# Gated delta-rule layer, then stick-breaking attention layer, with norms and residual

A Trainium2 kernel in raw Bass, and a series of changes to it. Each change is traced through the code, then its result is given.

The kernel runs two layers over 1024 tokens, first a gated delta rule and then stick-breaking attention, eight heads each. While the engines work on head h, PE also runs the 192 projection products of the next head: four weight blocks of two halves, 24 products to a half, with the halves alternating between `psum[:, 0]` and `psum[:, 1]`. Each compute engine holds a `Fill` that releases its share of this work (PE the products, ScalarE and Pool the weight splits, DVE or ScalarE the copies out of PSUM) up to product positions built from the gap tables. Counting semaphores order everything: product 24e waits in `proj_taken` until half e-2 has been copied out, and a block's first product waits for `lo_done`. Each engine's program order is fixed, so a fill placed before a wait must not need what lies behind that wait.

## The inputs

The reference program's inputs, by name, type and shape:

~~~text
x: float32 [1, 1024, 1024]
norm_w: float32 [2, 1024]
a_w_in: float32 [1, 1024, 4112]
a_conv_w: float32 [1, 4, 3072]
a_a_log: float32 [1, 8]
a_dt_bias: float32 [1, 8]
a_o_norm: float32 [1, 128]
a_w_out: float32 [1, 1024, 1024]
b_w_in: float32 [1, 1024, 4096]
b_w_out: float32 [1, 1024, 1024]
final_norm_w: float32 [1024]
~~~

## The kernel

This version passes the check below. Parts that the changes do not touch are left out, as marked.

~~~python
from contextlib import ExitStack
from math import log
import concourse.bass as bass
from concourse import mybir
ALU = mybir.AluOpType
ACT = mybir.ActivationFunctionType
F32 = mybir.dt.float32
F32R = mybir.dt.float32r
P = 128
D = 1024
T = 1024
KB = D // P
NC = T // P
H = 8
HALF = 512
MMS = 3 * KB
EPS = 1e-6
LEVELS = 7
BIG = 1e30
LN_EXP = "natural_log_exp_and_others"
PREP_GAPS = (34, 8, 12, 8, 10)
INV_GAPS = (2, 2, 2) * 5 + (2, 4)
REC_GAPS = (3, 4, 3) * 7 + (3, 4, 4)
B_GAPS = (18, 20)
ATT_GAPS = (20, 2, 7, 5, 3, 2, 9, 4, 3, 2, 8, 4, 3, 2, 8, 4, 3, 2, 7, 0, 3, 2, 6, 0, 3, 2, 6, 0, 3, 2, 6, 0)
class Signal:
    def __init__(self, handle, per, credit=0):
        self.handle, self.per, self.credit = handle, per, credit
    def wait(self, eng, rnd, n):
        eng.wait_ge(self.handle, (rnd + self.credit) * self.per + n)
def build(nc, x, norm_w, a_w_in, a_conv_w, a_a_log, a_dt_bias, a_o_norm, a_w_out,
          b_w_in, b_w_out, final_norm_w, out):
    V, A, G, PE = nc.vector, nc.scalar, nc.gpsimd, nc.tensor
    resid = nc.dram_tensor("resid", (2, KB, P, T), F32).ap()
    x_v = x.rearrange("a (n p) d -> (a p) n d", p=P)
    out_v = out.rearrange("a (n p) d -> n (a p) d", p=P)
    wa_v = a_w_in[0].rearrange("(k p) n -> p k n", p=P)
# ... lines 38 to 40 left out
    with ExitStack() as ctx:
        def sb(name, shape, dt=F32, stack=ctx):
            return stack.enter_context(nc.sbuf_tensor(name, shape, dt))
        def sem(name):
            return ctx.enter_context(nc.semaphore(name))
        psum = ctx.enter_context(nc.psum_tensor("psum", [P, 8, HALF], F32))
# ... lines 47 to 60 left out
        NORM_COL, ONORM_COL = 96, 120
# ... lines 62 to 72 left out
        def sd(name, shape):
            return sb(name, shape, stack=delta_mem)
        upto = sd("upto", [P, P])
        after = sd("after", [P, P])
        level = sd("level", [P, LEVELS, P])
        graw = sd("graw", [P, H, NC])
        gates = sd("gates", [P, H, 4, NC])
# ... lines 80 to 102 left out
        def flat(t):
            return t[:, :, :].rearrange("p a b -> p (a b)")
        def flat4(t):
            return t[:, :, :, :].rearrange("p a b c -> p (a b c)")
# ... lines 107 to 109 left out
        def part(t, half):
            return t[:, half * HALF:(half + 1) * HALF]
        def o_sq(half):
            return part(flat4(Lb), half)
        def o_rs(half):
            return part(flat4(inv), half)
        def o_nrm(half):
            return part(flat(dec), half)
        delta_mem.close()
        attn_mem = ExitStack()
        def sa(name, shape):
            return sb(name, shape, stack=attn_mem)
# ... lines 122 to 131 left out
        def sig(name, per, credit=0):
            return Signal(sem(name), per, credit)
# ... lines 134 to 170 left out
        tok_done = sig("tok_done", 4)
        lb_done = [sig(f"lb_done{g}", LEVELS) for g in range(2)]
        t0_done = [sig(f"t0_done{g}", 1) for g in range(2)]
        inv_mm = [sig(f"inv_mm{g}", 18) for g in range(2)]
# ... lines 175 to 206 left out
        av_ready = sig("av_ready", 12)
        bo_done = sig("bo_done", 2, 1)
        block = ctx.enter_context(nc.Block())
        engines = 5
        def arrive(eng):
            eng.drain().then_inc(phase, 1)
        def all_arrived(eng, n):
            eng.wait_ge(phase, engines * n)
        OUT_A, IN_B, OUT_B = H, H + 2, 2 * H + 2
        LAST = 4 * (OUT_B + 2)
        GATES = (-1, 3)
        B_COLS = (0, D, 3 * D, 2 * D)
        def number(q, b):
            return q * 4 + (b + 1)
        def load_w(eng, q, b, src):
            if not (isinstance(q, int) and number(q, b) < 2):
                eng.wait_ge(lo_done, number(q, b) - 1)
            eng.dma_start(w_raw[:, b % 2], src).then_inc(w_in[b % 2], 16)
# ... lines 225 to 229 left out
        def split_lo(q, b):
            G.wait_ge(hi_done, number(q, b) + 1)
            G.tensor_tensor(w_lo[:, b % 2], w_raw[:, b % 2], w_hi[:, b % 2].bitcast(F32),
                            ALU.subtract).then_inc(lo_done, 1)
        def products(q, b, first, last, u_round=None, by_k=False, frees=False):
            for m in range(first, last):
                if by_k:
                    k, half, part = m // 6, m % 6 // 3, m % 3
                else:
                    half, k, part = m // MMS, m % MMS // 3, m % 3
                if m == 0:
                    PE.wait_ge(lo_done, number(q, b) + 1)
                if k == 0 and part == 0 and not (isinstance(q, int) and number(q, b) * 2 + half < 2):
                    PE.wait_ge(proj_taken, number(q, b) * 2 + (half - 1))
                if u_round is not None and half == 0 and part == 0:
                    PE.wait_ge(u_lo_done, KB * u_round + k + 1)
                mm = PE.matmul(psum[:, half], (w_hi, w_hi, w_lo)[part][:, b % 2, k],
                               (u_hi, u_lo, u_hi)[part][:, k, half * HALF:(half + 1) * HALF],
                               start=k == 0 and part == 0, stop=k == KB - 1 and part == 2)
                if k == KB - 1 and part == 2:
                    mm.then_inc(proj_ready, 1)
                elif frees and half == 1 and part == 2:
                    mm.then_inc(u_free, 1)
        def project(q, first, last):
            for b in range(4):
                lo, hi = max(first - 2 * MMS * b, 0), min(last - 2 * MMS * b, 2 * MMS)
                if lo < hi:
                    products(q, b, lo, hi)
        class Fill:
            def __init__(self, run, unit):
                self.run, self.unit, self.done = run, unit, 0
            def to(self, products_before):
                while self.run is not None and self.done + self.unit <= products_before:
                    self.run(self.done // self.unit)
                    self.done += self.unit
        QUAD = 4 * 2 * MMS
        def positions(start, gaps):
            return [start + sum(gaps[:n]) for n in range(len(gaps) + 1)]
        AT_SUMS, AT_ARGS, AT_GRAM, AT_TOK, AT_T0, *_ = positions(PREP_GAPS[0], PREP_GAPS[1:])
        AT_INV = positions(AT_T0, INV_GAPS)[1:]
        AT_REC = positions(AT_INV[-1], REC_GAPS)
        TAP_INV = {l: (l - 1,) for l in range(1, LEVELS)}
        TAP_REC = {0: (6,), 1: (7,), 4: (8,), 5: (9,), 7: (10,), 8: (11,)}
        AT_VT, AT_SC1 = B_GAPS[0], B_GAPS[0] + B_GAPS[1]
        ATT = positions(AT_SC1, ATT_GAPS)[1:]
        ATT_SC, ATT_TR, ATT_AV, ATT_AV1 = (ATT[n::4] for n in range(4))
        Q_BLOCKS = list(range(NC - 1, -1, -1))
        GROUPS = [(s, g) for s in range(NC) for g in range((Q_BLOCKS[s] + 4) // 4)]
        def half_of(tensor, half):
            return tensor[:, 4 * half:4 * half + 4, :]
        def bank(n, blocks=4):
            return psum[:, n, 0:blocks * P].rearrange("p (a b) -> p a b", a=blocks)
        def banks(n):
            return psum[:, n:n + 2, :].rearrange("p a b -> p (a b)")
        gate_bank = banks(2).rearrange("p (n c) -> p n c", n=NC)
        CONSTS_A = 8 + 3 * LEVELS
        GATE_RAW = 5
        @block.sync
        def _(sp):
# ... lines 289 to 319 left out
            for cb in range(KB):
# ... lines 321 to 324 left out
                if n < KB:
                    load_w(sp, OUT_A, n, wao_v[:, :, n * P:(n + 1) * P])
                else:
                    load_w(sp, IN_B, n - KB, wb_v[:, :, B_COLS[n - KB]:B_COLS[n - KB] + P])
                if cb >= 1:
# ... lines 330 to 359 left out
        def _(pool):
            def select(view, base, channel, pattern, op, fill, n):
                pool.wait_ge(consts, n)
                G.affine_select(out=view, in_=view, compare_op=op, fill=fill, base=base,
                                pattern=pattern, channel_multiplier=channel).then_inc(consts, 1)
# ... lines 365 to 386 left out
            n += 2
            for l in range(LEVELS):
                size = 1 << l
                view = level[:, l, :].rearrange("p (a b c) -> p a b c", b=2, c=size)
# ... lines 391 to 396 left out
            def decay_sums(h):
                log_decay = graw[:, h, :].unsqueeze(2).broadcast_to((P, NC, P)) if isinstance(h, int) else \
                    graw[:, bass.ds(h, 1), :].rearrange("p a n -> p (a n)").unsqueeze(2).broadcast_to((P, NC, P))
                if not isinstance(h, int) or h > 0:
# ... lines 401 to 404 left out
            def head(h, follow):
                fill = Fill(None if not follow else lambda e: e % 2 == 1 and split_next(e // 2), MMS)
                def split_next(b):
                    nb = b + 2
                    split_lo(h + (1 + nb // 4), nb % 4)
                def level_mask(l, g):
                    if l == 0:
                        gram_done.wait(pool, h, 4 if g else 2)
                    else:
                        inv_mm[g].wait(pool, h, 1 if l == 1 else 3 * (l - 1) - 1)
                        if l == 1:
                            t0_done[g].wait(pool, h, 1)
                    G.tensor_tensor(Lb[:, g], half_of(dec, g),
                                    level[:, l:l + 1, :].broadcast_to((P, 4, P)), ALU.mult
                                    ).then_inc(lb_done[g].handle, 1)
                fill.to(AT_ARGS)
                dec_ready.wait(pool, h, 2)
                G.tensor_tensor(decT[:, :, :], decT[:, :, :],
                                upto[:, :].unsqueeze(1).broadcast_to((P, NC, P)), ALU.mult
                                ).then_inc(dec_mask.handle, 1)
                cur_done.wait(pool, h, 1)
                G.tensor_tensor(dec[:, :, :], dec[:, :, :],
                                cur[:, 0, :].unsqueeze(2).broadcast_to((P, NC, P)), ALU.mult
                                ).then_inc(dec_mask.handle, 1)
                fill.to(AT_TOK)
                for g in range(2):
                    level_mask(0, g)
                for l in range(1, LEVELS):
                    fill.to(AT_T0 if l < 3 else AT_INV[3 * l - 7])
                    for g in range(2):
                        level_mask(l, g)
                for n in range(NC):
                    fill.to(AT_REC[3 * n + 1])
                    if n == 1 and follow:
                        decay_sums(h + 1)
                fill.to(QUAD)
            split_lo(0, 1)
            split_lo(0, 2)
            pool.wait_ge(gate_dve, GATE_RAW)
            decay_sums(0)
            for b in range(1, 4):
# ... lines 446 to 466 left out
            def scale_gate(h):
                pool.wait_ge(proj_taken, number(h + IN_B, 2) * 2 + 2)
                G.tensor_tensor(b_raw[:, 2], b_raw[:, 2], rsb[:, :], ALU.mult).then_inc(gn_done.handle, 1)
# ... lines 470 to 479 left out
        def _(act):
            def square(rnd, cb):
                if cb >= 3:
                    acc_done.wait(act, rnd, cb - 2)
                A.activation(acc[:, :] if cb == 0 else sq[:, cb % 2], xT[:, cb, :], ACT.Square
                             ).then_inc(sq_done.handle, 1)
            def u_upper(rnd, cb):
                col = NORM_COL + KB * rnd + cb
                A.activation(u_hi[:, cb, :], xT[:, cb, :], ACT.Copy, scale=cols[:, col:col + 1]
                             ).then_inc(u_hi_done, 1)
# ... lines 490 to 494 left out
            def output_upper(q, k):
                if k == 0:
                    act.wait_ge(proj_ready, number(q, 0) * 2)
                A.activation(u_hi[:, k, :], o_all[:, k, :], ACT.Copy).then_inc(u_hi_done, 1)
            def take(q, b, half, dst):
                act.wait_ge(proj_ready, number(q, b) * 2 + (half + 1))
                A.activation(dst, psum[:, half], ACT.Copy).then_inc(proj_taken, 1)
            A.preload_act_table_set(LN_EXP)
            def transposed(cb):
                if cb % 2 == 0:
# ... lines 505 to 508 left out
                    act.wait_ge(xt_act, cb + 2)
                else:
                    act.wait_ge(xt_dve, cb + 1)
            act.wait_ge(cols_done, 1)
# ... lines 513 to 527 left out
            def split_a(nh, e):
                if e % 2 == 1:
                    split_hi(nh + (e // 2 + 2) // 4, (e // 2 + 2) % 4)
            def silu_a(nh):
                first = isinstance(nh, int) and nh == 0
                convs.wait(act, nh, 8)
                for n, s in enumerate((1, 0)):
                    A.activation(conv[:, s], conv[:, s], ACT.Silu).then_inc(silus.handle, 1)
                if not first:
                    vn_ready.wait(act, nh - 1, 8)
                for n, s in enumerate((1, 0)):
                    silus.wait(act, nh, n + 1)
                    A.activation(sq_kq[n], conv[:, s], ACT.Square).then_inc(sq_ready.handle, 1)
                convs.wait(act, nh, 12)
                A.activation(conv[:, 2], conv[:, 2], ACT.Silu).then_inc(silus.handle, 1)
                if not first:
                    og_done.wait(act, nh - 1, 2)
                act.wait_ge(proj_taken, number(nh, 3) * 2 + 2)
                A.activation(z_s[:, :], raw[:, 1, 3:], ACT.Silu).then_inc(silus.handle, 1)
                A.preload_act_table_set(LN_EXP)
# ... lines 548 to 566 left out
            def head(h, follow):
                fill = Fill(None if not follow else lambda e: split_a(h + 1, e), MMS)
                fill.to(AT_SUMS)
                for n in range(2):
                    sums_ready.wait(act, h, n + 1)
                    A.activation(rs_kq[n], banks(2 + 2 * n), ACT.Ln, bias=eps_d[:, 0:1]).then_inc(ln_done.handle, 1)
                for n in range(2):
                    ln_done.wait(act, h, n + 1)
                    A.activation(rs_kq[n], rs_kq[n], ACT.Exp, scale=-0.5,
                                 bias=(0.0, q_scale[:, 0:1])[n]).then_inc(rs_ready.handle, 1)
                fill.to(AT_ARGS)
                for n, (dst, bk) in enumerate(((flat(decT), 6), (flat(dec), 2), (eg, 4))):
                    args_ready.wait(act, h, n + 1)
                    A.activation(dst, banks(bk), ACT.Exp).then_inc(dec_ready.handle, 1)
                fill.to(AT_T0)
                for g in range(2):
                    inv_mm[g].wait(act, h, 1)
                    A.activation(half_of(invT, g), bank(2 + 2 * g), ACT.Copy).then_inc(inv_ev[g].handle, 1)
                for l in range(1, LEVELS):
                    fill.to(AT_T0 if l == 1 else AT_INV[3 * l - 4])
                    for g in range(2):
                        inv_mm[g].wait(act, h, 3 * l - 1)
                        A.activation(Xs[:, g], bank(2 + 2 * g), ACT.Copy).then_inc(inv_ev[g].handle, 1)
                    if l < LEVELS - 1:
                        fill.to(AT_INV[3 * l - 3])
                        for g in range(2):
                            inv_mm[g].wait(act, h, 3 * l + 1)
                            A.activation(inv[:, g], bank(2 + 2 * g), ACT.Copy).then_inc(inv_ev[g].handle, 1)
                    if not follow:
                        output_upper(OUT_A, l - 1)
                for n in range(NC):
                    fill.to(AT_REC[3 * n + 1])
                    vn_ready.wait(act, h, n + 1)
                    A.activation(v_new[:, :], psum[:, 3, 0:P], ACT.Copy).then_inc(vn_done.handle, 1)
                    if n % 4 == 3:
                        o_ready.wait(act, h, n // 4 + 1)
                        A.activation(o_sq(n // 4), psum[:, 4 + n // 4], ACT.Square).then_inc(osq_done.handle, 1)
                    if n == 0 and not follow:
                        output_upper(OUT_A, LEVELS - 1)
                    if n in (5, NC - 1):
                        half = n // 4 if n == NC - 1 else 0
                        osum_ready.wait(act, h, half + 1)
                        A.activation(o_rs(half), psum[:, 7], ACT.Ln, bias=eps_d[:, 0:1], scale=1.0 / P
                                     ).then_inc(oln_done.handle, 1)
                        oln_done.wait(act, h, half + 1)
                        A.activation(o_rs(half), o_rs(half), ACT.Exp, scale=-0.5).then_inc(ors_ready.handle, 1)
                fill.to(QUAD)
                if follow:
                    silu_a(h + 1)
            with act.Fori(0, H - 1) as h:
                head(h, True)
            head(H - 1, False)
            arrive(act)
            all_arrived(act, 2)
            output_upper(OUT_A, H - 1)
            def out_block(cb):
                act.wait_ge(proj_taken, number(OUT_A, cb) * 2 + 2)
                split_hi(OUT_A + (cb + 2) // 4 if cb + 2 < KB else IN_B, (cb + 2) % 4)
                if cb == KB - 1:
                    u_upper(1, cb)
# ... lines 627 to 636 left out
            def take_b(nh, e):
                b, half = e // 2, e % 2
                if half == 0 and not (isinstance(nh, int) and nh == 0):
                    if b < 2:
                        bqk_done.wait(act, nh - 1, b + 1)
                    elif b == 2:
                        bg_done.wait(act, nh - 1, 1)
                    else:
                        vt_ready.wait(act, nh - 1, 2)
                take(nh + IN_B, b, half, b_raw[:, b, half * HALF:(half + 1) * HALF])
# ... lines 647 to 650 left out
            def attend(h, follow):
                fill = Fill(None if not follow else lambda e: take_b(h + 1, e), MMS)
                gn_done.wait(act, h, 1)
                bo_done.wait(act, h - 1, 2)
                A.activation(b_g[:, :], b_raw[:, 2], ACT.Silu).then_inc(bg_done.handle, 1)
                A.preload_act_table_set(LN_EXP)
                def softplus(s):
                    w, slot, bk = (Q_BLOCKS[s] + 1) * P, s % 2, 2 + 2 * (s % 2)
                    mask_done.wait(act, h, s + 1)
                    A.activation(soft[:, slot, 0:w], banks(bk)[:, 0:w], ACT.Abs).then_inc(soft_a.handle, 1)
                    soft_a.wait(act, h, s + 1)
                    A.activation(soft[:, slot, 0:w], soft[:, slot, 0:w], ACT.Exp, scale=-1.0).then_inc(soft_b.handle, 1)
                    soft_b.wait(act, h, s + 1)
                    A.activation(soft[:, slot, 0:w], soft[:, slot, 0:w], ACT.Ln, bias=1.0).then_inc(soft_c.handle, 1)
                fill.to(AT_SC1)
                softplus(0)
                for s in range(NC):
                    if s + 1 < NC:
                        softplus(s + 1)
                    w, slot = (Q_BLOCKS[s] + 1) * P, s % 2
                    arg_done.wait(act, h, s + 1)
                    A.activation(stick[:, slot, 0:w], stick[:, slot, 0:w], ACT.Exp).then_inc(a_done.handle, 1)
                    if not follow and s < H - 1:
                        output_upper(OUT_B, s)
                    fill.to(ATT_TR[s])
                fill.to(QUAD)
            with act.Fori(0, H - 1) as h:
                attend(h, True)
            attend(H - 1, False)
            arrive(act)
            all_arrived(act, 4)
            output_upper(OUT_B, H - 1)
            for cb in range(KB - 2):
                act.wait_ge(proj_taken, number(OUT_B, cb) * 2 + 2)
                split_hi(OUT_B + (cb + 2) // 4, (cb + 2) % 4)
            for n in range(NC):
                act.wait_ge(fin_ready, n + 1)
# ... lines 688 to 697 left out
        def _(dve):
# ... lines 699 to 708 left out
            def rms_by_tokens(rnd):
                dve.wait_ge(rst_ready, rnd + 1)
                V.tensor_copy(rs_tok[:, :], psum[:, 5, 0:NC]).then_inc(rst_done, 1)
# ... lines 712 to 731 left out
            def by_head(t):
                return t.rearrange("p n h -> p h n")
# ... lines 734 to 760 left out
            def conv_tap(nh, tap_no):
                first = isinstance(nh, int) and nh == 0
                s, w = tap_no // 4, tap_no % 4
                if tap_no == 0:
                    w_src = taps[:, :, :, 0] if first else \
                        taps[:, :, :, bass.ds(nh, 1)].rearrange("p w s a -> p w (s a)")
                    V.tensor_copy(curw[:, :, :], w_src).then_inc(curw_done.handle, 1)
# ... lines 768 to 771 left out
                if w == 0:
# ... lines 773 to 775 left out
                    V.tensor_scalar(conv[:, s], tap, curw[:, w, s:s + 1], None, ALU.mult
                                    ).then_inc(convs.handle, 1)
                else:
                    convs.wait(dve, nh, tap_no)
                    V.scalar_tensor_tensor(out=conv[:, s], in0=tap, scalar=curw[:, w, s:s + 1],
                                           in1=conv[:, s], op0=ALU.mult, op1=ALU.add
                                           ).then_inc(convs.handle, 1)
            def take_a(nh, e):
                b, half = e // 2, e % 2
                if half == 0:
                    if b < 2 and not (isinstance(nh, int) and nh == 0):
                        if b == 0:
                            convs.wait(dve, nh - 1, 12)
                        else:
                            silus.wait(dve, nh - 1, 4)
                    if b >= 2:
# ... lines 792 to 802 left out
            def head(h, follow):
                fill = Fill(None if not follow else lambda e: take_a(h + 1, e), MMS)
                def taps_at(stops, n):
                    for tap_no in stops.get(n, ()):
                        if follow:
                            conv_tap(h + 1, tap_no)
                        elif tap_no < H - 1:
                            output_lower(1, tap_no)
                src = gates[:, h] if isinstance(h, int) else \
                    gates[:, bass.ds(h, 1)].rearrange("p a g n -> p (a g) n")
                dve.wait_ge(gate_dve, 6)
                dve.wait_ge(gate_act, 8)
                V.tensor_copy(cur[:, :, :], src).then_inc(cur_done.handle, 1)
                fill.to(AT_ARGS)
                for n, (dst, s) in enumerate(((kT, 1), (qT, 0))):
                    rs_ready.wait(dve, h, n + 1)
                    V.tensor_tensor(flat(dst), conv[:, s], rs_kq[n], ALU.mult).then_inc(norm_done.handle, 1)
# ... lines 820 to 822 left out
                for half in range(2):
                    for n, (dst, bk) in enumerate(((dec, (6, 2)[half]), (decT, (7, 3)[half]))):
                        gram_ready.wait(dve, h, 2 * half + n + 1)
                        V.tensor_tensor(half_of(dst, half), bank(bk), half_of(dst, half), ALU.mult
# ... lines 827 to 841 left out
                for g in range(2):
                    lb_done[g].wait(dve, h, 1)
                    V.scalar_tensor_tensor(out=inv[:, g], in0=Lb[:, g], scalar=-1.0,
                                           in1=ident[:, :].unsqueeze(1).broadcast_to((P, 4, P)),
                                           op0=ALU.mult, op1=ALU.add).then_inc(t0_done[g].handle, 1)
                for l in range(1, LEVELS):
                    fill.to(AT_INV[3 * l - 3])
                    for g in range(2):
                        inv_mm[g].wait(dve, h, 3 * l)
                        V.tensor_tensor(half_of(invT, g), half_of(invT, g), bank(3 + 2 * g), ALU.subtract
                                        ).then_inc(inv_up[g].handle, 1)
                    taps_at(TAP_INV, l)
                def norm_o(half):
                    t = slice(half * HALF, (half + 1) * HALF)
                    dst = o_all[:, h, t] if isinstance(h, int) else \
                        o_all[:, bass.ds(h, 1), t].rearrange("p a t -> p (a t)")
                    o_copied.wait(dve, h, half + 1)
                    ors_ready.wait(dve, h, half + 1)
                    V.tensor_tensor(o_nrm(half), o_nrm(half), o_rs(half), ALU.mult).then_inc(on_done.handle, 1)
                    on_done.wait(dve, h, half + 1)
                    silus.wait(dve, h, 4)
                    V.tensor_tensor(dst, o_nrm(half), z_s[:, t], ALU.mult).then_inc(og_done.handle, 1)
                for n in range(NC):
                    fill.to(AT_REC[3 * n])
                    if n == 0:
                        tok_done.wait(dve, h, 3)
                        V.tensor_copy(rhs[:, :], v_beta[:, 0, :]).then_inc(rhs_done.handle, 1)
                    else:
                        ks_ready.wait(dve, h, n)
                        if n == 4:
                            tok_done.wait(dve, h, 4)
                        V.scalar_tensor_tensor(out=rhs[:, :], in0=psum[:, 2, 0:P], scalar=cur[:, 1, n:n + 1],
                                               in1=v_beta[:, n, :], op0=ALU.mult, op1=ALU.add
                                               ).then_inc(rhs_done.handle, 1)
                    taps_at(TAP_REC, n)
                    if n == 6:
                        norm_o(0)
                    fill.to(AT_REC[3 * n + 2])
                    if n < NC - 1:
                        su_ready.wait(dve, h, n + 1)
                        if n == 0:
                            V.tensor_copy(state[:, 1], psum[:, 6, 0:P]).then_inc(state_done.handle, 1)
                        else:
                            state_done.wait(dve, h, n)
                            V.scalar_tensor_tensor(out=state[:, (n + 1) % 2], in0=state[:, n % 2],
                                                   scalar=cur[:, 3, n:n + 1], in1=psum[:, 6, 0:P],
                                                   op0=ALU.mult, op1=ALU.add).then_inc(state_done.handle, 1)
                    if n % 4 == 3:
                        half = n // 4
                        osq_done.wait(dve, h, half + 1)
                        V.tensor_scalar(o_nrm(half), psum[:, 4 + half], cols[:, ONORM_COL:ONORM_COL + 1], None,
                                        ALU.mult).then_inc(o_copied.handle, 1)
                taps_at(TAP_REC, NC)
                fill.to(AT_REC[-1])
                norm_o(1)
                fill.to(QUAD)
            with dve.Fori(0, H - 1) as h:
                head(h, True)
            head(H - 1, False)
            arrive(dve)
            all_arrived(dve, 2)
            output_lower(1, H - 1)
            def add_residual(q, cb):
                back = (cb // 2 + 1) + (0 if q == OUT_A else KB // 2)
                dve.wait_ge(res_back[cb % 2], 16 * back)
                for half in range(2):
                    t = slice(half * HALF, (half + 1) * HALF)
                    dve.wait_ge(proj_ready, number(q, cb) * 2 + half + 1)
# ... lines 910 to 920 left out
            def attend(h, follow):
                dve.wait_ge(proj_taken, number(h + IN_B, 1) * 2 + 2)
                V.scalar_tensor_tensor(out=b_q[:, :], in0=b_raw[:, 0], scalar=float(P) ** -0.5, in1=rsb[:, :],
                                       op0=ALU.mult, op1=ALU.mult).then_inc(bqk_done.handle, 1)
                V.tensor_tensor(b_k[:, :], b_raw[:, 1], rsb[:, :], ALU.mult).then_inc(bqk_done.handle, 1)
                for half in range(2):
                    vt_ready.wait(dve, h, half + 1)
                    V.tensor_tensor(half_of(b_v, half), bank(6 + half),
                                    rs_tok[:, 4 * half:4 * half + 4].unsqueeze(2).broadcast_to((P, 4, P)),
                                    ALU.mult).then_inc(vt_done.handle, 1)
                def mask(s):
                    if s < NC:
                        qb = Q_BLOCKS[s]
                        diag = banks(2 + 2 * (s % 2))[:, qb * P:(qb + 1) * P]
                        sc_ready.wait(dve, h, s + 1)
                        V.tensor_tensor(diag, diag, causal[:, :], ALU.min).then_inc(mask_done.handle, 1)
                def copy_aT(s, group):
                    for i, (gs, g) in enumerate(GROUPS):
                        if gs != s or g != group:
                            continue
                        n = min(4, Q_BLOCKS[s] + 1 - 4 * g)
                        at_ready.wait(dve, h, i + 1)
                        if i >= 2:
                            av_ready.wait(dve, h, i - 1)
                        V.tensor_copy(aT[:, i % 2, 0:n], bank(6, n)).then_inc(at_done.handle, 1)
                    if group == 1 and s >= 0 and s % 4 == 3:
                        half = 1 - s // 4
                        t = slice(half * HALF, (half + 1) * HALF)
                        dst = o_all[:, h, t] if isinstance(h, int) else \
                            o_all[:, bass.ds(h, 1), t].rearrange("p a t -> p (a t)")
                        av_ready.wait(dve, h, (8, 12)[s // 4])
                        bg_done.wait(dve, h, 1)
                        V.tensor_tensor(dst, psum[:, 7], b_g[:, t], ALU.mult).then_inc(bo_done.handle, 1)
                dve.wait_ge(consts, CONSTS_A + 2)
                mask(0)
                for s in range(NC):
                    w, slot, bk = (Q_BLOCKS[s] + 1) * P, s % 2, 2 + 2 * (s % 2)
                    mask(s + 1)
                    soft_c.wait(dve, h, s + 1)
                    V.scalar_tensor_tensor(out=soft[:, slot, 0:w], in0=banks(bk)[:, 0:w], scalar=0.0,
                                           in1=soft[:, slot, 0:w], op0=ALU.max, op1=ALU.add
                                           ).then_inc(sp_done.handle, 1)
                    sp_done.wait(dve, h, s + 1)
                    V.tensor_tensor_scan(stick[:, slot, 0:w][:, ::-1], soft[:, slot, 0:w][:, ::-1],
                                         soft[:, slot, 0:w][:, ::-1], 0.0, ALU.add, ALU.bypass
                                         ).then_inc(scan_done.handle, 1)
                    copy_aT(s - 1, 0)
                    scan_done.wait(dve, h, s + 1)
                    V.tensor_tensor(stick[:, slot, 0:w], banks(bk)[:, 0:w], stick[:, slot, 0:w],
                                    ALU.subtract).then_inc(arg_done.handle, 1)
                    copy_aT(s - 1, 1)
                    if not follow and s < H - 1:
                        output_lower(3, s)
                for g in range(2):
                    copy_aT(NC - 1, g)
            dve.sem_inc(bo_done.handle, 2)
            dve.wait_ge(rst_done, 2)
            with dve.Fori(0, H - 1) as h:
# ... lines 979 to 993 left out
        def _(pe):
# ... lines 995 to 1040 left out
            for i, m in enumerate((upto, after, ones)):
                PE.matmul(psum[:, 4, 64 * i:64 * i + 64], m[:, :], flat_g, start=True, stop=True
                          ).then_inc(gate_pe, 1)
            project(0, 2 * MMS, QUAD)
            def head(h, follow):
                fill = Fill(None if not follow else lambda m: project(h + 1, m, m + 1), 1)
                fill.to(AT_SUMS)
                for n in range(2):
# ... lines 1049 to 1072 left out
                silus.wait(pe, h, 3)
                for s, (src, bk) in enumerate(((flat(kT), 4), (conv[:, 2], 6))):
                    if s == 1:
                        gram_done.wait(pe, h, 2)
                    for half in range(2):
# ... lines 1078 to 1081 left out
                        mm.then_inc(tok_ready.handle, 1)
                fill.to(AT_T0)
                tok_done.wait(pe, h, 2)
                for g in range(2):
# ... lines 1086 to 1088 left out
                    mm.then_inc(inv_mm[g].handle, 1)
                for l in range(1, LEVELS):
                    for g in range(2):
                        lb_done[g].wait(pe, h, l + 1)
# ... lines 1093 to 1098 left out
                        mm.then_inc(inv_mm[g].handle, 1)
                    fill.to(AT_INV[3 * l - 3])
                    for g in range(2):
                        inv_ev[g].wait(pe, h, 2 * l)
# ... lines 1103 to 1105 left out
                        mm.then_inc(inv_mm[g].handle, 1)
                    fill.to(AT_INV[3 * l - 2])
                    if l < LEVELS - 1:
                        for g in range(2):
                            inv_up[g].wait(pe, h, l)
# ... lines 1111 to 1113 left out
                            mm.then_inc(inv_mm[g].handle, 1)
                        fill.to(AT_INV[3 * l - 1])
                for g in range(2):
                    inv_up[g].wait(pe, h, LEVELS - 1)
                tok_done.wait(pe, h, 4)
                for n in range(NC):
                    if n > 0:
                        state_done.wait(pe, h, n)
                        PE.matmul(psum[:, 2, 0:P], kT[:, n, :], state[:, n % 2], start=True, stop=True
                                  ).then_inc(ks_ready.handle, 1)
                    fill.to(AT_REC[3 * n + 1])
                    rhs_done.wait(pe, h, n + 1)
                    PE.matmul(psum[:, 3, 0:P], invT[:, n, :], rhs[:, :], start=True, stop=True
                              ).then_inc(vn_ready.handle, 1)
                    half, t = n // 4, slice(n % 4 * P, (n % 4 + 1) * P)
                    if n > 0:
                        PE.matmul(psum[:, 4 + half, t], state[:, n % 2], qT[:, n, :], start=True, stop=False)
                    fill.to(AT_REC[3 * n + 2])
                    vn_done.wait(pe, h, n + 1)
                    if n < NC - 1:
                        PE.matmul(psum[:, 6, 0:P], k_tail[:, n, :], v_new[:, :], start=True, stop=True
                                  ).then_inc(su_ready.handle, 1)
                    mm = PE.matmul(psum[:, 4 + half, t], v_new[:, :], decT[:, n, :], start=n == 0, stop=True)
                    if n % 4 == 3:
                        mm.then_inc(o_ready.handle, 1)
                    fill.to(AT_REC[3 * n + 3])
                    if not follow and n < H - 1:
                        products(OUT_A, 0, 6 * n, 6 * n + 6, 1, by_k=True)
                    if n in (5, NC - 1):
                        part_no = n // 4 if n == NC - 1 else 0
                        osq_done.wait(pe, h, part_no + 1)
                        if part_no == 1:
                            oln_done.wait(pe, h, 1)
                        PE.matmul(psum[:, 7], ones[:, :], o_sq(part_no), start=True, stop=True
                                  ).then_inc(osum_ready.handle, 1)
                fill.to(QUAD)
                o_copied.wait(pe, h, 2)
                oln_done.wait(pe, h, 2)
            with pe.Fori(0, H - 1) as h:
                head(h, True)
            head(H - 1, False)
            arrive(pe)
            products(OUT_A, 0, 6 * KB - 6, 6 * KB, 1, by_k=True)
            project(OUT_A, 2 * MMS, QUAD)
            project(OUT_A + 1, 0, QUAD - 2 * MMS)
            products(OUT_A + 1, 3, 0, 2 * MMS, by_k=True, frees=True)
            products(IN_B, 0, 0, 2 * MMS, 2, by_k=True)
            block_sum(1)
            arrive(pe)
            project(IN_B, 2 * MMS, 4 * MMS)
            rms_to_tokens(1)
            project(IN_B, 4 * MMS, QUAD)
            def attend(h, follow):
                fill = Fill(None if not follow else lambda m: project(h + (IN_B + 1), m, m + 1), 1)
                def scores(s):
                    if s >= NC:
                        return
                    w, bk, qb = (Q_BLOCKS[s] + 1) * P, 2 + 2 * (s % 2), Q_BLOCKS[s]
                    if s >= 2:
                        arg_done.wait(pe, h, s - 1)
                    for c in range(0, w, HALF):
                        n = min(HALF, w - c)
                        mm = PE.matmul(psum[:, bk + c // HALF, 0:n], b_q[:, qb * P:(qb + 1) * P],
                                       b_k[:, c:c + n], start=True, stop=True)
                    mm.then_inc(sc_ready.handle, 1)
                def weigh(s):
                    qb = Q_BLOCKS[s]
                    t = slice(qb % 4 * P, (qb % 4 + 1) * P)
                    fill.to(ATT_TR[s])
                    a_done.wait(pe, h, s + 1)
                    if s == 4:
                        bo_done.wait(pe, h, 1)
                    for i, (gs, g) in enumerate(GROUPS):
                        if gs != s:
                            continue
                        n = min(4, qb + 1 - 4 * g)
                        if i >= 1:
                            at_done.wait(pe, h, i)
                        for j in range(n):
                            blk = 4 * g + j
                            mm = PE.transpose(psum[:, 6, j * P:(j + 1) * P],
                                              stick[:, s % 2, blk * P:(blk + 1) * P], ident[:, :])
                        mm.then_inc(at_ready.handle, 1)
                        fill.to((ATT_AV, ATT_AV1)[g][s])
                        at_done.wait(pe, h, i + 1)
                        for j in range(n):
                            blk = 4 * g + j
                            mm = PE.matmul(psum[:, 7, t], b_v[:, blk, :], aT[:, i % 2, j],
                                           start=blk == 0, stop=blk == qb)
                        mm.then_inc(av_ready.handle, 1)
                bqk_done.wait(pe, h, 2)
                scores(0)
                fill.to(AT_VT)
                pe.wait_ge(proj_taken, number(h + IN_B, 3) * 2 + 2)
                bo_done.wait(pe, h - 1, 2)
                for half in range(2):
                    for i in range(4):
                        n = 4 * half + i
                        mm = PE.transpose(psum[:, 6 + half, i * P:(i + 1) * P],
                                          b_raw[:, 3, n * P:(n + 1) * P], ident[:, :])
                    mm.then_inc(vt_ready.handle, 1)
                fill.to(AT_SC1)
                scores(1)
                vt_done.wait(pe, h, 2)
                for s in range(NC):
                    fill.to(ATT_SC[s])
                    scores(s + 2)
                    weigh(s)
                    if not follow and s < H - 1:
                        products(OUT_B, 0, 6 * s, 6 * s + 6, 3, by_k=True)
                fill.to(QUAD)
            all_arrived(pe, 3)
            with pe.Fori(0, H - 1) as h:
                attend(h, True)
            attend(H - 1, False)
            bo_done.wait(pe, H - 1, 2)
            arrive(pe)
            products(OUT_B, 0, 6 * KB - 6, 6 * KB, 3, by_k=True)
            project(OUT_B, 2 * MMS, QUAD)
            project(OUT_B + 1, 0, QUAD)
            all_arrived(pe, 4)
            pe.wait_ge(proj_taken, 2 * LAST + 2)
            for n in range(NC):
                if n >= 2:
                    pe.wait_ge(fin_done, n - 1)
                for cb in range(KB):
                    mm = PE.transpose(psum[:, 2 + 2 * (n % 2) + cb // 4, cb % 4 * P:(cb % 4 + 1) * P],
                                      xT[:, cb, n * P:(n + 1) * P], ident[:, :])
                mm.then_inc(fin_ready, 1)
_INS = ["x", "norm_w", "a_w_in", "a_conv_w", "a_a_log", "a_dt_bias", "a_o_norm", "a_w_out",
        "b_w_in", "b_w_out", "final_norm_w"]
def kernel(**inputs):
# ... lines 1246 to 1250 left out
    for name in _INS:
        a = np.ascontiguousarray(inputs[name])
        arrays[f"in_{name}"] = a
        args.append(nc.dram_tensor(f"in_{name}", a.shape, mybir.dt.from_np(a.dtype), kind="ExternalInput").ap())
    out = nc.dram_tensor("out", inputs["x"].shape, F32, kind="ExternalOutput").ap()
# ... lines 1256 to 1259 left out
~~~

## The check

Each version is built for the chip and then run in the instruction-level simulator with its race detector on. The run must end, and the outputs must be finite and agree with the reference within bounds. A version can fail by a data race (a PSUM bank conflict among them), a semaphore race, a deadlock, NaN or inf, wrong values, a read of memory that it has not written, or a refusal by the build. The simulator fills memory that was never written with NaN and refuses most reads of bytes that still belong to an earlier tile.

## Change 1, to the kernel above

~~~diff
--- before.py
+++ after.py
@@ -18,11 +18,11 @@
 LEVELS = 7
 BIG = 1e30
 LN_EXP = "natural_log_exp_and_others"
-PREP_GAPS = (34, 8, 12, 8, 10)
-INV_GAPS = (2, 2, 2) * 5 + (2, 4)
-REC_GAPS = (3, 4, 3) * 7 + (3, 4, 4)
+PREP_GAPS = (40, 10, 12, 12, 10)
+INV_GAPS = (2, 2, 1) * 5 + (2, 2)
+REC_GAPS = (2, 4, 3) * 7 + (2, 4, 2)
 B_GAPS = (18, 20)
-ATT_GAPS = (20, 2, 7, 5, 3, 2, 9, 4, 3, 2, 8, 4, 3, 2, 8, 4, 3, 2, 7, 0, 3, 2, 6, 0, 3, 2, 6, 0, 3, 2, 6, 0)
+ATT_GAPS = (10, 2, 7, 4, 3, 2, 7, 4, 3, 2, 7, 4, 3, 2, 7, 4, 3, 2, 7, 0, 3, 2, 6, 0, 3, 2, 6, 0, 3, 2, 6, 0)
 class Signal:
     def __init__(self, handle, per, credit=0):
         self.handle, self.per, self.credit = handle, per, credit
@@ -268,8 +268,8 @@
         AT_SUMS, AT_ARGS, AT_GRAM, AT_TOK, AT_T0, *_ = positions(PREP_GAPS[0], PREP_GAPS[1:])
         AT_INV = positions(AT_T0, INV_GAPS)[1:]
         AT_REC = positions(AT_INV[-1], REC_GAPS)
-        TAP_INV = {l: (l - 1,) for l in range(1, LEVELS)}
-        TAP_REC = {0: (6,), 1: (7,), 4: (8,), 5: (9,), 7: (10,), 8: (11,)}
+        TAP_INV = {l: (l - 1,) for l in range(1, 5)}
+        TAP_REC = {n: t for n, t in enumerate(((4,), (5,), (6,), (7,), (), (8,), (9,), (10, 11)))}
         AT_VT, AT_SC1 = B_GAPS[0], B_GAPS[0] + B_GAPS[1]
         ATT = positions(AT_SC1, ATT_GAPS)[1:]
         ATT_SC, ATT_TR, ATT_AV, ATT_AV1 = (ATT[n::4] for n in range(4))
@@ -430,7 +430,7 @@
                 for g in range(2):
                     level_mask(0, g)
                 for l in range(1, LEVELS):
-                    fill.to(AT_T0 if l < 3 else AT_INV[3 * l - 7])
+                    fill.to(AT_T0 if l == 1 else AT_INV[3 * l - 4])
                     for g in range(2):
                         level_mask(l, g)
                 for n in range(NC):
@@ -583,24 +583,27 @@
                     inv_mm[g].wait(act, h, 1)
                     A.activation(half_of(invT, g), bank(2 + 2 * g), ACT.Copy).then_inc(inv_ev[g].handle, 1)
                 for l in range(1, LEVELS):
-                    fill.to(AT_T0 if l == 1 else AT_INV[3 * l - 4])
+                    fill.to(AT_INV[3 * l - 3])
                     for g in range(2):
                         inv_mm[g].wait(act, h, 3 * l - 1)
                         A.activation(Xs[:, g], bank(2 + 2 * g), ACT.Copy).then_inc(inv_ev[g].handle, 1)
                     if l < LEVELS - 1:
-                        fill.to(AT_INV[3 * l - 3])
+                        fill.to(AT_INV[3 * l - 2])
                         for g in range(2):
                             inv_mm[g].wait(act, h, 3 * l + 1)
                             A.activation(inv[:, g], bank(2 + 2 * g), ACT.Copy).then_inc(inv_ev[g].handle, 1)
                     if not follow:
                         output_upper(OUT_A, l - 1)
                 for n in range(NC):
-                    fill.to(AT_REC[3 * n + 1])
+                    fill.to(AT_REC[3 * n + 2])
                     vn_ready.wait(act, h, n + 1)
                     A.activation(v_new[:, :], psum[:, 3, 0:P], ACT.Copy).then_inc(vn_done.handle, 1)
+                    fill.to(AT_REC[3 * n + 3])
                     if n % 4 == 3:
                         o_ready.wait(act, h, n // 4 + 1)
                         A.activation(o_sq(n // 4), psum[:, 4 + n // 4], ACT.Square).then_inc(osq_done.handle, 1)
+                    if n == NC - 1:
+                        fill.to(QUAD)
                     if n == 0 and not follow:
                         output_upper(OUT_A, LEVELS - 1)
                     if n in (5, NC - 1):
@@ -610,7 +613,6 @@
                                      ).then_inc(oln_done.handle, 1)
                         oln_done.wait(act, h, half + 1)
                         A.activation(o_rs(half), o_rs(half), ACT.Exp, scale=-0.5).then_inc(ors_ready.handle, 1)
-                fill.to(QUAD)
                 if follow:
                     silu_a(h + 1)
             with act.Fori(0, H - 1) as h:
@@ -665,6 +667,7 @@
                 fill.to(AT_SC1)
                 softplus(0)
                 for s in range(NC):
+                    fill.to(ATT_SC[s])
                     if s + 1 < NC:
                         softplus(s + 1)
                     w, slot = (Q_BLOCKS[s] + 1) * P, s % 2
@@ -672,7 +675,6 @@
                     A.activation(stick[:, slot, 0:w], stick[:, slot, 0:w], ACT.Exp).then_inc(a_done.handle, 1)
                     if not follow and s < H - 1:
                         output_upper(OUT_B, s)
-                    fill.to(ATT_TR[s])
                 fill.to(QUAD)
             with act.Fori(0, H - 1) as h:
                 attend(h, True)
@@ -874,8 +876,6 @@
                                                in1=v_beta[:, n, :], op0=ALU.mult, op1=ALU.add
                                                ).then_inc(rhs_done.handle, 1)
                     taps_at(TAP_REC, n)
-                    if n == 6:
-                        norm_o(0)
                     fill.to(AT_REC[3 * n + 2])
                     if n < NC - 1:
                         su_ready.wait(dve, h, n + 1)
@@ -891,10 +891,10 @@
                         osq_done.wait(dve, h, half + 1)
                         V.tensor_scalar(o_nrm(half), psum[:, 4 + half], cols[:, ONORM_COL:ONORM_COL + 1], None,
                                         ALU.mult).then_inc(o_copied.handle, 1)
-                taps_at(TAP_REC, NC)
-                fill.to(AT_REC[-1])
+                    if n == 5:
+                        norm_o(0)
+                fill.to(QUAD)
                 norm_o(1)
-                fill.to(QUAD)
             with dve.Fori(0, H - 1) as h:
                 head(h, True)
             head(H - 1, False)
@@ -1137,6 +1137,8 @@
                     if n % 4 == 3:
                         mm.then_inc(o_ready.handle, 1)
                     fill.to(AT_REC[3 * n + 3])
+                    if n == NC - 1:
+                        fill.to(QUAD)
                     if not follow and n < H - 1:
                         products(OUT_A, 0, 6 * n, 6 * n + 6, 1, by_k=True)
                     if n in (5, NC - 1):
@@ -1146,7 +1148,6 @@
                             oln_done.wait(pe, h, 1)
                         PE.matmul(psum[:, 7], ones[:, :], o_sq(part_no), start=True, stop=True
                                   ).then_inc(osum_ready.handle, 1)
-                fill.to(QUAD)
                 o_copied.wait(pe, h, 2)
                 oln_done.wait(pe, h, 2)
             with pe.Fori(0, H - 1) as h:
@@ -1205,7 +1206,6 @@
                 scores(0)
                 fill.to(AT_VT)
                 pe.wait_ge(proj_taken, number(h + IN_B, 3) * 2 + 2)
-                bo_done.wait(pe, h - 1, 2)
                 for half in range(2):
                     for i in range(4):
                         n = 4 * half + i
~~~

The change retunes the gap tables, moves `fill.to`, `norm_o(0)` and convolution-tap positions in `head` and `attend`, and removes `bo_done.wait(pe, h - 1, 2)` before the `b_raw` transposes. Two things are to be checked: whether DVE's final read of `psum[:, 7]` is ordered before those transposes by another wait, and whether `fill.to(QUAD)` ahead of the last `osum_ready` leaves no engines waiting on each other.

DVE's last read of the bank for a head is `V.tensor_tensor(dst, psum[:, 7], b_g[:, t], ALU.mult)` in `copy_aT(NC - 1, g)`. In the next `attend` DVE issues `b_q` and then `b_k`, each posting `bqk_done`, and PE passes `bqk_done.wait(pe, h, 2)` before `scores(0)` and the transposes. The second increment is on `b_k`, a VectorE compute instruction issued after the read, so once PE has passed that wait the read is over.

At n = 7 PE posts `o_ready` 2 and runs on to position 192. Its last bank start, product 168, needs half 5 taken, and DVE took it at `fill.to(AT_REC[11])` = 146. ScalarE posts `osq_done` 2, and DVE `o_copied` 2, ahead of their own `fill.to(QUAD)`. Their remaining split and copy need nothing past product 191, which PE issues before `osq_done.wait(pe, h, part_no + 1)`. `osum_ready` 2, `ors_ready` 2 and `norm_o(1)` then follow in one direction, with no engine waiting on a later one.

Verdict: it passes the check.

Result: the version passed the check.

## Change 2, on top of change 1

~~~diff
--- before.py
+++ after.py
@@ -1221,12 +1221,12 @@
                     weigh(s)
                     if not follow and s < H - 1:
                         products(OUT_B, 0, 6 * s, 6 * s + 6, 3, by_k=True)
+                bo_done.wait(pe, h, 2)
                 fill.to(QUAD)
             all_arrived(pe, 3)
             with pe.Fori(0, H - 1) as h:
                 attend(h, True)
             attend(H - 1, False)
-            bo_done.wait(pe, H - 1, 2)
             arrive(pe)
             products(OUT_B, 0, 6 * KB - 6, 6 * KB, 3, by_k=True)
             project(OUT_B, 2 * MMS, QUAD)
~~~

The change puts `bo_done.wait(pe, h, 2)` at the end of `attend`, before `fill.to(QUAD)`, and drops the single wait after the last head. Two things are to be checked: whether DVE can reach its second `bo_done` increment without any product of that final `fill`, and whether every head's reads of `psum[:, 7]` finish before PE's next writes there.

PE reaches the new wait with `ATT_AV[7]` = 154 products issued and `av_ready` at 12. DVE's second increment sits in `copy_aT(NC - 1, g)` for g = 1 and waits for `av_ready` 12 and `bg_done` 1. Before it, DVE needs `soft_c` 8 and `at_ready` 12, and the latter needs `a_done` 8. ScalarE's last copy ahead of `a_done` 8 is at `fill.to(ATT_SC[7])` = 146: half 5, which ends at product 143. Halves 6 and 7 come in ScalarE's own `fill.to(QUAD)`, after `a_done` 8. Products 154 to 191 are therefore needed by nothing that leads to `bo_done`.

`bo_done` has per 2 and credit 1, so `wait(pe, h, 2)` asks for 2h + 4. DVE supplies 2 through `dve.sem_inc(bo_done.handle, 2)` and 2 per head, which is exactly 2h + 4 once both reads of head h are done. Inside a head, `bo_done.wait(pe, h, 1)` at s = 4 separates the two uses of `psum[:, 7]`. For head H - 1 the final fill has no `run`, so the wait still stands directly before `arrive(pe)`.

Verdict: it passes the check.

Result: the version passed the check.

## Change 3, to the kernel above

~~~diff
--- before.py
+++ after.py
@@ -18,11 +18,11 @@
 LEVELS = 7
 BIG = 1e30
 LN_EXP = "natural_log_exp_and_others"
-PREP_GAPS = (34, 8, 12, 8, 10)
-INV_GAPS = (2, 2, 2) * 5 + (2, 4)
-REC_GAPS = (3, 4, 3) * 7 + (3, 4, 4)
+PREP_GAPS = (34, 10, 12, 12, 10)
+INV_GAPS = (2, 2, 1) * 5 + (2, 2)
+REC_GAPS = (2, 4, 3) * 7 + (2, 4, 7)
 B_GAPS = (18, 20)
-ATT_GAPS = (20, 2, 7, 5, 3, 2, 9, 4, 3, 2, 8, 4, 3, 2, 8, 4, 3, 2, 7, 0, 3, 2, 6, 0, 3, 2, 6, 0, 3, 2, 6, 0)
+ATT_GAPS = (10, 2, 7, 4, 3, 2, 7, 4, 3, 2, 7, 4, 3, 2, 7, 4, 3, 2, 7, 0, 3, 2, 6, 0, 3, 2, 6, 0, 3, 2, 6, 0)
 class Signal:
     def __init__(self, handle, per, credit=0):
         self.handle, self.per, self.credit = handle, per, credit
~~~

The change retunes `PREP_GAPS`, `INV_GAPS`, `REC_GAPS` and `ATT_GAPS`, leaving every wait and `fill.to` call in place. Two things are to be checked: whether the `ATT_TR` positions let `take_b` free projection banks before PE needs them, and whether `take_a` has copied both halves of block 2 when `TAP_REC[4]` issues `conv_tap` 8 after `AT_REC[12]`.

Product 24e waits until half e-2 is taken. With the new `ATT_GAPS` PE crosses 72 at `ATT_AV[1]` = 73, 96 at `ATT_TR[3]` = 98, 120 at `ATT_AV[4]` = 121 and 144 at `ATT_SC[7]` = 146. ScalarE takes halves 1, 2, 3 and 4 after `ATT_TR` 50, 82, 98 and 126, each in an earlier s. Half 0 is taken at `fill.to(AT_SC1)` = 38, before product 48. This place holds.

`AT_T0` is 78, `AT_INV[16]` is 107, and each n of `AT_REC` adds 9, so `AT_REC[12]` = 143. DVE's fill takes half 5 only when 120 + 24 <= target, and 143 is one short. `conv_tap(h + 1, 8)` has s = 2 and needs the whole of block 2, so DVE stops at n = 4.

Behind that tap in DVE's own program stand `fill.to(AT_REC[14])` = 149, which would take half 5, and `state_done` 5. PE waits for `state_done` 5 at n = 5, ScalarE waits for `vn_ready` 6 from PE, and ScalarE's own `take` calls lie behind that wait. The circle is closed.

Verdict: it deadlocks.

Result: the version deadlocked.

~~~text
DeadlockException: Deadlock detected!
simulate(): machine quiescent with 19 timeline(s) still parked — deadlock:
  Core 0: DVE waits for ACT, ACT waits for PE, PE waits for DVE.
  The program has branches, so an instruction said to be still to come may never run.
  Core 0: DVE is stuck at I-1855 (TensorScalarPtr, kernel.py:776): proj_taken (Sem
~~~

## Change 4, to the kernel above

~~~diff
--- before.py
+++ after.py
@@ -18,7 +18,7 @@
 LEVELS = 7
 BIG = 1e30
 LN_EXP = "natural_log_exp_and_others"
-PREP_GAPS = (34, 8, 12, 8, 10)
+PREP_GAPS = (30, 6, 10, 6, 12)
 INV_GAPS = (2, 2, 2) * 5 + (2, 4)
 REC_GAPS = (3, 4, 3) * 7 + (3, 4, 4)
 B_GAPS = (18, 20)
~~~

The change alters only `PREP_GAPS`, so the later positions in `head`, through `AT_INV` and `AT_REC`, come after fewer projection products. Two things are to be checked: whether `take_a` has copied both halves of block 1 when `TAP_INV[5]` issues `conv_tap` 4 after `AT_INV[12]`, and whether it has copied both halves of block 2 when `TAP_REC[4]` issues `conv_tap` 8.

`PREP_GAPS` now puts `AT_T0` at 64, and the gaps of 2 give `AT_INV[12]` = 90. DVE's fill advances in units of 24: half 3, products 72 to 95, is copied only at a target of 96 or more. At l = 5 DVE has therefore copied three halves, posts `inv_up` 5 and issues `conv_tap(h + 1, 4)`, whose s = 1 needs both halves of block 1. The missing copy is in `fill.to(AT_INV[15])` = 96 of l = 6, behind the tap in DVE's own program.

The other `proj_taken` producer is ScalarE's `take`, whose printed calls are in `take_b`. ScalarE waits for `vn_ready` 1 at n = 0. PE posts that only after `inv_up[g].wait(pe, h, LEVELS - 1)`, which asks for 6. DVE posts 6 at l = 6, behind the same tap. DVE, ScalarE and PE wait in a ring.

Block 2 is short as well: `AT_REC[12]` = 140, below the 144 that half 5 needs. That tap comes later in `head`, so the inversion loop stops first.

Verdict: it deadlocks.

Result: the version deadlocked.

~~~text
DeadlockException: Deadlock detected!
simulate(): machine quiescent with 9 timeline(s) still parked — deadlock:
  Core 0: DVE waits for ACT, ACT waits for PE, PE waits for DVE.
  The program has branches, so an instruction said to be still to come may never run.
  Core 0: DVE is stuck at I-1789 (TensorScalarPtr, kernel.py:776): proj_taken (Sem117) is 13 and must be >= 14. ACT I-1134 (Activation, kernel.py:501) would add 1, but comes 132 instructions after I-865, where ACT is stuck; 55 more instructions would add to it.
  Core 0: ACT is stuck at I-865 (Activation, kernel.py:600): vn_ready (Sem180) is 0 and must be >= 1. PE I-3368 (Matmult, kernel.py:1126) would add 1, but comes 6 instructions after I-3356, where PE is stuck; 15 more instructions would add to it.
[cut]
~~~

## Change 5, to the kernel above

~~~diff
--- before.py
+++ after.py
@@ -18,11 +18,11 @@
 LEVELS = 7
 BIG = 1e30
 LN_EXP = "natural_log_exp_and_others"
-PREP_GAPS = (34, 8, 12, 8, 10)
-INV_GAPS = (2, 2, 2) * 5 + (2, 4)
-REC_GAPS = (3, 4, 3) * 7 + (3, 4, 4)
+PREP_GAPS = (36, 10, 12, 12, 10)
+INV_GAPS = (2, 2, 1) * 5 + (2, 2)
+REC_GAPS = (2, 4, 3) * 7 + (2, 4, 6)
 B_GAPS = (18, 20)
-ATT_GAPS = (20, 2, 7, 5, 3, 2, 9, 4, 3, 2, 8, 4, 3, 2, 8, 4, 3, 2, 7, 0, 3, 2, 6, 0, 3, 2, 6, 0, 3, 2, 6, 0)
+ATT_GAPS = (10, 2, 7, 4, 3, 2, 7, 4, 3, 2, 7, 4, 3, 2, 7, 4, 3, 2, 7, 0, 3, 2, 6, 0, 3, 2, 6, 0, 3, 2, 6, 0)
 class Signal:
     def __init__(self, handle, per, credit=0):
         self.handle, self.per, self.credit = handle, per, credit
@@ -1221,12 +1221,12 @@
                     weigh(s)
                     if not follow and s < H - 1:
                         products(OUT_B, 0, 6 * s, 6 * s + 6, 3, by_k=True)
+                bo_done.wait(pe, h, 2)
                 fill.to(QUAD)
             all_arrived(pe, 3)
             with pe.Fori(0, H - 1) as h:
                 attend(h, True)
             attend(H - 1, False)
-            bo_done.wait(pe, H - 1, 2)
             arrive(pe)
             products(OUT_B, 0, 6 * KB - 6, 6 * KB, 3, by_k=True)
             project(OUT_B, 2 * MMS, QUAD)
~~~

The change retunes the gap tables, moves PE's final `bo_done` wait into the end of each `attend`, and keeps the `h - 1` wait before the transposes. Two things are to be checked: whether the second `bo_done` increment is reachable before `fill.to(QUAD)` runs, and whether `take_a` has copied both halves of block 2 before `TAP_REC[4]` issues `conv_tap` 8.

PE meets the new wait after `weigh(7)`, with `ATT_AV[7]` = 154 products issued. The second increment needs `av_ready` 12, `bg_done` 1 and, earlier, `a_done` 8. ScalarE's copies ahead of `a_done` 8 stop at `fill.to(ATT_TR[6])` = 137, half 4, which ends at product 119. PE's own starts below 154 are covered too: 72, 96, 120 and 144 need halves 1 to 4, taken after `ATT_TR` 50, 82, 98 and 126 in earlier iterations. DVE therefore posts `bo_done` with no product of the final fill. The kept wait on h - 1 asks for a count already reached.

`AT_T0` is 80 and `AT_INV[16]` is 109, so `AT_REC[12]` = 109 + 36 = 145. Half 5 is copied once the target reaches 144, so `fill.to(AT_REC[12])` takes it ahead of `taps_at(TAP_REC, 4)`. PE issues product 143 in its `fill.to(AT_REC[3 * n + 3])` at n = 3, also 145. That call needs `rhs_done` 4 and `vn_done` 4, and nothing of DVE's n = 4. Block 2 is complete when `conv_tap` 8 runs.

Verdict: it passes the check.

Result: the version passed the check.

## Change 6, on top of change 5

~~~diff
--- before.py
+++ after.py
@@ -1221,12 +1221,12 @@
                     weigh(s)
                     if not follow and s < H - 1:
                         products(OUT_B, 0, 6 * s, 6 * s + 6, 3, by_k=True)
-                bo_done.wait(pe, h, 2)
                 fill.to(QUAD)
             all_arrived(pe, 3)
             with pe.Fori(0, H - 1) as h:
                 attend(h, True)
             attend(H - 1, False)
+            bo_done.wait(pe, H - 1, 2)
             arrive(pe)
             products(OUT_B, 0, 6 * KB - 6, 6 * KB, 3, by_k=True)
             project(OUT_B, 2 * MMS, QUAD)
~~~

The change removes `bo_done.wait(pe, h, 2)` from the end of `attend` and restores one wait for head `H - 1` before PE's `arrive`. Two things are to be checked: whether `bo_done.wait(pe, h - 1, 2)` orders DVE's reads of `psum[:, 7]` before the next head's transposes, and whether the trailing products of `fill.to(QUAD)` touch nothing that wait had protected.

`bo_done` has per 2 and credit 1, so `bo_done.wait(pe, h - 1, 2)` asks for 2h + 2. DVE supplies 2 through `dve.sem_inc(bo_done.handle, 2)` and 2 per head, so the count reaches 2h + 2 only when both reads of `psum[:, 7]` in head h - 1 have finished. The wait stands directly above the transposes into `psum[:, 6 + half, ...]`. Only `scores(0)`, in banks 2 and 3, and products up to `AT_VT` = 18 precede it.

The trailing products 154 to 191 write `psum[:, half]`, banks 0 and 1. By the Trainium skill's PSUM page a collision and a cleared written-bit both concern one bank, so bank 7 is untouched. `scores(0)` of the next head overwrites banks that DVE last read no later than s = 6. PE has already passed `a_done` 8, which ScalarE posts after `arg_done` 8. Bank 6 is covered by `at_done` 12. For head H - 1 the fill has no `run`, and `bo_done.wait(pe, H - 1, 2)` asks for 18 = 2 + 16 before `arrive(pe)`.

Verdict: it passes the check.

Result: the version passed the check.

## Change 7, on top of change 6

~~~diff
--- before.py
+++ after.py
@@ -610,7 +610,6 @@
                                      ).then_inc(oln_done.handle, 1)
                         oln_done.wait(act, h, half + 1)
                         A.activation(o_rs(half), o_rs(half), ACT.Exp, scale=-0.5).then_inc(ors_ready.handle, 1)
-                fill.to(QUAD)
                 if follow:
                     silu_a(h + 1)
             with act.Fori(0, H - 1) as h:
@@ -665,6 +664,7 @@
                 fill.to(AT_SC1)
                 softplus(0)
                 for s in range(NC):
+                    fill.to(ATT_SC[s])
                     if s + 1 < NC:
                         softplus(s + 1)
                     w, slot = (Q_BLOCKS[s] + 1) * P, s % 2
~~~

The change deletes ScalarE's `fill.to(QUAD)` at the end of `head` and adds `fill.to(ATT_SC[s])` before `softplus(s + 1)` in `attend`. Two things are to be checked: whether each `take_b` placed ahead of `softplus` gets its `proj_ready` without PE needing that `softplus`, and whether ScalarE's remaining `fill.to` calls in `head` issue every `split_hi` that Pool awaits through `hi_done`.

ScalarE now copies up to `ATT_SC[s]` before `softplus(s + 1)`. PE reaches `fill.to(ATT_SC[s])` after `weigh(s - 1)`, which needs `a_done` s and copies by DVE that follow `soft_c` s + 1, the count of `softplus(s)`. It stands before `scores(s + 2)` and `a_done` s + 1, so this place holds.

In `head`, ScalarE's last target is `AT_REC[22]` = 174, below the 192 that e = 7 needs. In head 0 it splits blocks 2 and 3 of head 1 and block 0 of head 2, bringing `hi_done` from 7 to 10. `split_hi(2, 1)` is never issued. Pool's `fill.to(QUAD)` runs `split_lo(2, 1)`, which waits for 11. ScalarE's `split_hi(2, 2)` in head 1, at `fill.to(AT_T0)`, supplies 11 for the wrong block and lets Pool on.

In head 1 Pool's `fill.to(AT_TOK)` = 70 runs `split_lo(2, 2)` and waits for 12, ahead of `level_mask(0, g)`. DVE waits for `lb_done[0]` 1, PE for DVE's `t0_done[0]`, and ScalarE for `inv_mm[0]` 1. Its next split is behind that wait, so the ring is closed.

Verdict: it deadlocks.

Result: the version deadlocked.

~~~text
DeadlockException: Deadlock detected!
simulate(): machine quiescent with 26 timeline(s) still parked — deadlock:
  core 0 I-1707: parked on SemWait { wait: SyncWait { sync_type: semaphore, id: 168, ant_name: Some("lb_done0"), wait_mode: sem_ge_reg, wait_value: None, wait_reg: Some("DVE_tmp_1704") }, receive_overhead_ns: 7 }
  core 0 I-1709: parked on DeviceAcquire { device: Engine { engine: DVE, component: WAIT_STAGE }, role: OTHER, parts: DeviceParts { mask: 65535, mode: 0 } }
  core 0 I-3059: parked on DeviceAcquire { device: Engine { engine: PE, component: WAIT_STAGE }, role: OTHER, parts: DeviceParts { mask: 65535, mode: 0 } }
  core 0 I-3059: parked on SemWait { wait: SyncWait { sync_type: semaphore, id: 170, ant_name: Some("t0_done0"), wait_mode: sem_ge_reg, wait_value: None, wait_reg: Some("PE_tmp_2881") }, receive_overhead_ns: 29 }
[cut]
~~~
